# A change to a kernel

A Trainium2 kernel in raw Bass. Each change is traced through the code before it is run; then its result is given, and at the end why.

## The inputs

From the reference program:

~~~python
D_MODEL = 1024
BATCH = 1
SEQ = 512
DEPTH = 1
MOBA_HEADS = 8
MOBA_HEAD_DIM = 64
MOBA_BLOCK = 256
MOBA_TOPK = 3
MOBA_Q_CHUNK = 32
GLA_HEADS = 4
GLA_DK = D_MODEL // 2 // GLA_HEADS
GLA_DV = D_MODEL // GLA_HEADS
GLA_GATE_RANK = 16
GLA_GATE_TAU = 16.0
GLA_CHUNK = 64
T5_BUCKETS = 32
T5_MAX_DIST = 128
D_FF = 4 * D_MODEL
EPS = 1e-6
MOBA_WIDTH = MOBA_HEADS * MOBA_HEAD_DIM
GLA_K_WIDTH = GLA_HEADS * GLA_DK
GLA_V_WIDTH = GLA_HEADS * GLA_DV
IN_SPLIT_SIZES = (MOBA_WIDTH, MOBA_WIDTH, MOBA_WIDTH,
                  GLA_K_WIDTH, GLA_K_WIDTH, GLA_V_WIDTH, GLA_GATE_RANK, GLA_V_WIDTH,
                  D_MODEL, D_MODEL)
IN_SPLIT_POINTS = tuple(sum(IN_SPLIT_SIZES[:i + 1]) for i in range(len(IN_SPLIT_SIZES) - 1))
D_IN = sum(IN_SPLIT_SIZES)
DEPTH_2 = 2
FOX_HEADS = 8
FOX_HEAD_DIM = 64
FOX_WIDTH = FOX_HEADS * FOX_HEAD_DIM
RET_HEADS = 4
RET_HEAD_DIM = 128
RET_WIDTH = RET_HEADS * RET_HEAD_DIM
MIX_WIDTH = FOX_WIDTH + RET_WIDTH
D_FF_2 = 4 * D_MODEL
def setup_inputs(seed=0):
    out = dict(first_inputs(seed))
    for name, value in second_inputs(seed + 1).items():
        if name != "x":
            out[name + "_2"] = value
    return out
def setup_inputs(seed=0):
    import zlib
    import numpy as np
    out = dict(_drawn_inputs(seed))
    spreads = {}
    factors = {'moba_q_norm_g': 8.0,
     'moba_k_norm_g': 8.0,
     'gla_gate_bias': 3.581,
     'gla_out_norm_g': 3.25,
     'ret_gn_g_2': 8.0}
    for name, (base, spread) in spreads.items():
        noise = np.random.default_rng([zlib.crc32(name.encode()), seed]).standard_normal(out[name].shape)
        drawn = base * np.exp(spread * noise) if base else spread * noise
        out[name] = jnp.asarray(drawn.astype(out[name].dtype))
    for name, factor in factors.items():
        out[name] = (out[name] * factor).astype(out[name].dtype)
    return out
~~~

## The kernel

This version passes the check below. Parts that the changes do not touch are left out, as marked.

~~~python
from contextlib import ExitStack
import numpy as np
import concourse.bass as bass
from concourse import mybir
F32 = mybir.dt.float32
F32R = mybir.dt.float32r
BF16 = mybir.dt.bfloat16
U32 = mybir.dt.uint32
ALU = mybir.AluOpType
ACT = mybir.ActivationFunctionType
KB = 1024
S = 512
NEG = -1.0e30
C_ID, C_BLK, C_GM, C_CM, C_COS, C_SIN, C_DEC, C_OH, C_END = 0, 128, 256, 384, 512, 1024, 1536, 3584, 4224
V_G1, V_G2, V_MQ, V_MK, V_GB, V_GO, V_LN1G, V_LN1B, V_LN2G, V_LN2B, V_RG, V_BF, V_T5, V_END = (
    0, 8, 16, 17, 18, 22, 24, 40, 56, 72, 88, 96, 98, 106)
# ... lines 17 to 48 left out
    def __init__(self, handle):
        self.h, self.n = handle, 0
class Queue:
    def __init__(self, sem):
        self.sem, self.ops, self.seen = sem, [], {}
    def op(self, fn, *waits, sem=None, inc=1, signal=True):
        need = {}
        for s, v in flat(waits):
            if v > self.seen.get(s, 0):
                need[s] = max(need.get(s, 0), v)
        self.seen.update(need)
        s = (sem or self.sem) if signal else None
        if s:
            s.n += inc
        self.ops.append((list(need.items()), fn, s, inc))
        return (s, s.n) if s else None
    def run(self, eng):
        for need, fn, s, inc in self.ops:
# ... lines 67 to 69 left out
            if s:
                ins.then_inc(s.h, inc)
def build(nc, xT, w_in, gate_up, w_bm, w_bg, w_out, w_up, w_down, w_in2, w_out2, w_ff1, w_ff2,
          consts, params, out, vrev, cneg):
    ctx = ExitStack()
    with ctx:
        base = -(-nc.sbuf_base // 64) * 64
        def at(name, off_kb, shape, dt=F32):
            return nc.alloc_sbuf_tensor_at(name, shape, dt, offset=base + int(off_kb * KB))
        def sem(name):
            return Sem(ctx.enter_context(nc.semaphore(name)))
        PE, V, A, G, SP = (Queue(sem(n)) for n in ("s_pe", "s_dve", "s_act", "s_pool", "s_sp"))
        s_st = [sem(f"s_stage{i}") for i in range(2)]
        s_whi, s_wlo, s_wpe = sem("s_whi"), sem("s_wlo"), sem("s_wpe")
# ... lines 84 to 88 left out
        g0 = 112
        cst = at("cst", g0, [128, 256])
        ones = at("ones", g0 + 1, [128, 128])
        onec = at("onec", g0 + 1.5, [128, 128])
        onev = at("onev", g0 + 2, [128, 128])
        prm = at("prm", g0 + 2.5, [128, V_END])
# ... lines 95 to 99 left out
        rB = at("rB", g0 + 5, [128, S])
        tB = at("tB", g0 + 7, [128, S])
        accq = at("accq", g0 + 9, [128, S])
        g0 -= 1
        H = at("H", g0 + 12, [128, 8, S])
        ident, blk = cst[:, 0:128], cst[:, 128:256]
        epsc = rcol[:, 8:9]
        eps5 = rcol[:, 9:10]
        rtok = rcol[:, 0:4]
        banks = [ctx.enter_context(nc.psum_tensor(f"ps{i}", [128, 512], F32)) for i in range(8)]
        free = [None] * 8
        def done(*queues):
            return [(q.sem, q.sem.n) for q in queues]
        slabs, pieces = [], []
        def slab(src, k0, k1, c0, c1, kind):
# ... lines 115 to 120 left out
            slabs.append((v, nk, ncol))
            for j, c in enumerate(cuts):
                pieces.append((n, c, j == len(cuts) - 1))
        def cols(src, c0, c1, k0=0, k1=8):
            for c in range(c0, c1, 256):
                slab(src, k0, k1, c, min(c + 256, c1), "T")
# ... lines 127 to 130 left out
        cols(w_in, 0, 1024)
        values(w_in, 1024, 1536)
        cols(w_in, 3584, 3600)
        cols(w_in, 1536, 2560)
        values(w_in, 2560, 3584)
        cols(w_in, 3600, 4624)
        cols(w_in, 4624, 5648)
        cols(w_in, 5648, 6672)
        for c in (0, 512):
            slab(w_bm, 0, 4, c, c + 512, "B")
        cols(w_bg, 0, 1024)
        cols(w_out, 0, 1024)
        for g in range(4):
# ... lines 144 to 152 stand in the diff
            cols(w_out2[L], 0, 1024)
            for g in range(4):
                cols(w_ff1[L], 1024 * g, 1024 * g + 1024)
                cols(w_ff2[L], 0, 1024, 8 * g, 8 * g + 8)
        st_landed, st_free = {}, [None, None]
        w_tok, w_free = {}, [None] * 4
        state = {"slab": 0, "prep": 0, "use": 0, "bank": 0}
        def load_slab():
            n = state["slab"]
            if n == len(slabs):
                return
            state["slab"] += 1
            v, nk, ncol = slabs[n]
            dst = stage[n % 2][:, 0:nk * ncol].rearrange("p (k c) -> p k c", k=nk)
            st_landed[n] = SP.op(lambda e: e.dma_start(dst, v), st_free[n % 2], sem=s_st[n % 2], inc=16)
        def prepare():
            i = state["prep"]
            if i == len(pieces):
                return
            state["prep"] += 1
            n, (k0, k1, c0, c1), last = pieces[i]
            _, nk, ncol = slabs[n]
            src = stage[n % 2][:, 0:nk * ncol].rearrange("p (k c) -> p k c", k=nk)[:, k0:k1, c0:c1]
            size = (k1 - k0) * (c1 - c0)
            hi, lo = (w[i % 4][:, 0:size].rearrange("p (k c) -> p k c", k=k1 - k0) for w in (wh, wl))
            t_hi = A.op(lambda e: e.activation(hi, src, ACT.Copy), st_landed[n], w_free[i % 4], sem=s_whi)
            t_lo = V.op(lambda e: e.tensor_tensor(lo, src, hi.bitcast(F32), ALU.subtract),
                        st_landed[n], t_hi, w_free[i % 4], sem=s_wlo)
            w_tok[i] = (hi, lo, t_hi, t_lo)
# ... lines 182 to 203 stand in the diff
            state["bank"] += 1
            return b
        def gemm(x, nk, evac):
            i, w = piece()
            width = w[0].shape[2]
            for c0 in range(0, width, 128):
                m = min(128, width - c0)
                b = next_bank()
                o = banks[b][0:m, :]
                for k in range(nk):
                    t = product(o, w, k, slice(c0, c0 + m), x, k, k == 0, k == nk - 1, free[b] if k == 0 else None)
                    tick()
                free[b] = evac(o, t)
            w_free[i % 4] = x.free = t
        def gemm_pair(x, evac0, evac1, order=range(8), between=None):
            two = [(piece(), next_bank()) for _ in range(2)]
            for n, k in enumerate(order):
                for (i, w), b in two:
                    t = product(banks[b][:, :], w, k, slice(0, 128), x, k, n == 0, n == 7, free[b] if n == 0 else None)
                    if n == 7:
                        w_free[i % 4] = t
                        x.free = t
                        free[b] = t
                    tick()
            if between:
                between()
            for ((i, w), b), evac in zip(two, (evac0, evac1)):
                free[b] = evac(banks[b][:, :], free[b])
        def gemm_tok(x, evac):
            for q in range(4):
                i, (hi, lo, t_hi, t_lo) = piece()
                for b in range(4):
                    for k in range(2):
                        kk = 2 * q + k
                        sl = slice(128 * b, 128 * b + 128)
# ... lines 239 to 244 left out
                        t = PE.op(lambda e, k=k, kk=kk, sl=sl, o=o, lo=lo: e.matmul(o, x.hi[:, kk, sl], lo[:, k, :],
                                                                                    start=False, stop=(kk == 7)),
                                  t_lo, sem=s_wpe, signal=(k == 1))
# ... lines 248 to 253 left out
        background, pace = [], [0.0, 0.0]
# ... lines 255 to 271 left out
        def spaced(what, n):
            for f in what:
                for _ in range(n):
                    yield
                f()
# ... lines 277 to 279 left out
        def split(x, k, src, t_src, sc=None, after=None):
            hi, lo = x.hi[:, k, :], x.lo[:, k, :]
            if sc is None:
                t1 = A.op(lambda e: e.activation(hi, src, ACT.Copy), t_src, x.free, after)
                t2 = V.op(lambda e: e.tensor_tensor(lo, src, hi.bitcast(F32), ALU.subtract), t1, t_src, x.free, after)
            else:
                t1 = A.op(lambda e: e.activation(hi, src, ACT.Copy, scale=sc), t_src, x.free, after)
                t2 = V.op(lambda e: e.scalar_tensor_tensor(out=lo, in0=src, scalar=sc, in1=hi.bitcast(F32),
                                                           op0=ALU.mult, op1=ALU.subtract), t1, t_src, x.free, after)
            x.t[k] = [t1, t2]
            return [t1, t2]
        s_c = [sem(f"s_load{i}") for i in range(14)]
        xv = xT.rearrange("(k p) t -> p k t", p=128)
        def load_x(k):
            return SP.op(lambda e: e.dma_start(H[:, 2 * k:2 * k + 2, :], xv[:, 2 * k:2 * k + 2, :]),
                         sem=s_c[k], inc=16)
        t_prm = A.op(lambda e: e.dma_start(prm[:, :], params), sem=s_c[4], inc=16)
        t_x = [load_x(0)]
# ... lines 298 to 300 left out
        t_cst = A.op(lambda e: e.dma_start(cst[:, :], consts[:, 0:256]), sem=s_c[5], inc=16)
        cm2 = at("cm2", g0 + 72, [128, 256])
        t_cm2 = A.op(lambda e: e.dma_start(cm2[:, :], consts[:, 256:512]), sem=s_c[11], inc=16)
        oh = at("oh", g0 + 60, [33, 640])
        t_oh = A.op(lambda e: e.dma_start(oh[:, :], consts[0:33, C_OH:C_OH + 640]), sem=s_c[6], inc=16)
        gup = at("gup", g0 + 92, [16, 512])
        t_gup = A.op(lambda e: e.dma_start(gup[:, :], gate_up), sem=s_c[7], inc=16)
# ... lines 308 to 321 left out
        sq = [at("sq0", g0 + 76, [128, S]), at("sq1", g0 + 78, [128, S])]
        def stats(t_in, src, get, tiles, bank, scaled, eps, dst, extra=None):
            t_acc = None
            for n, k in enumerate(tiles):
                s = sq[n % 2]
                t_s = A.op(lambda e, k=k, s=s: e.activation(s[:, :], get(k), ACT.Square), t_in[k], sq_free[n % 2])
                t_m = PE.op(lambda e, s=s, n=n: e.matmul(banks[bank][:, :], scaled, s[:, :], start=(n == 0),
                                                    stop=(n == len(tiles) - 1)), t_s, free[bank] if n == 0 else None,
                            t_const)
                sq_free[n % 2] = t_m
            t = A.op(lambda e: e.activation(tB[:, :], banks[bank][:, :], ACT.Ln, bias=eps), t_m, rb_free[0])
            free[bank] = t
            t = A.op(lambda e: e.activation(dst, tB[:, :], ACT.Exp, scale=-0.5), t, extra)
            rb_free[0] = t
            return t
        sq_free, rb_free = [None, None], [None]
        t_acc = None
# ... lines 339 to 348 left out
        def rms_scale(t_acc, rb_use=None):
            t_m = PE.op(lambda e: e.matmul(banks[4][:, :], onec[:, :], accq[:, :], start=True, stop=True),
                        t_acc, free[4], t_const)
            t = A.op(lambda e: e.activation(tB[:, :], banks[4][:, :], ACT.Ln, bias=epsc), t_m, rb_free[0], t_const)
            free[4] = t
            t = A.op(lambda e: e.activation(rB[:, :], tB[:, :], ACT.Exp, scale=-0.5), t, rb_use)
            rb_free[0] = t
            t_rB[:] = [t]
        t_rB, t_rtok = [], []
# ... lines 358 to 374 left out
        def t5_bias():
# ... lines 376 to 384 left out
            t = SP.op(lambda e: e.dma_start(vrev, many), t, sem=s_c[8], inc=16)
            src = bass.AP(tensor=vrev.tensor, offset=vrev.offset + 127, ap=[[639, 128], [128 * 640, 8], [1, S]])
            return SP.op(lambda e: e.dma_start(E[:, :, :], src), t, t_xread, sem=s_c[9], inc=16)
# ... lines 388 to 485 left out
            def ev(o, t):
                t_qk[j] = to_sb(qk[:, j, :], t_rB)(o, t)
                return t_qk[j]
            return ev
        gemm_pair(P, ev_qk(0), ev_qk(1), between=first_scale)
# ... lines 491 to 518 left out
        pace[0] = 0.56
# ... lines 520 to 522 left out
            def ev(o, t, j=j):
                t_gqk[j] = to_sb(gqk[:, j, :], t_rB)(o, t)
                return t_gqk[j]
# ... lines 526 to 537 left out
        on = at("on", g0 + 60, [128, 8, S])
# ... lines 539 to 557 left out
        def gla():
            last = [tg0, tg1]
            for hd in range(4):
# ... lines 561 to 601 left out
                for n in range(7):
# ... lines 603 to 609 left out
                    else:
                        t_s = V.op(lambda e, n=n, b=b: e.scalar_tensor_tensor(
# ... lines 612 to 617 left out
                for vh in range(2):
# ... lines 619 to 634 left out
                    last = [t_l, t_o]
# ... lines 636 to 647 left out
                for vh in range(2):
                    o = on[:, 2 * hd + vh, :]
                    t2 = V.op(lambda e, o=o, vh=vh: e.scalar_tensor_tensor(
# ... lines 651 to 653 left out
                last = [last, t2, t_s, t_at]
                yield
        background.append(gla())
        pace[0] = 0.62
        t_go, t_gm = [None] * 8, [None] * 8
        for j in range(8):
            def ev(o, t, j=j):
                t_go[j] = V.op(lambda e: e.tensor_tensor(go[:, j, :], o, rB[:, :], ALU.mult), t, t_rB, t_moba)
                return t_go[j]
            gemm(P, 8, ev)
        for j in range(8):
            def ev(o, t, j=j):
                t_gm[j] = V.op(lambda e: e.tensor_tensor(gm[:, j, :], o, rB[:, :], ALU.mult), t, t_rB, t_moba)
                return t_gm[j]
# ... lines 668 to 684 left out
        background.append(spaced([lambda j=j: gate_output(j) for j in range(8)], 3))
        background.append(spaced([lambda j=j: sigmoid_of(gm, j, t_gm) for j in range(8)], 3))
        pace[0] = 1.0
        for j in range(8):
            def ev(o, t, j=j):
                t_gg[j] = V.op(lambda e: e.tensor_tensor(gh[:, j, :], o, rB[:, :], ALU.mult), t, t_gla)
                return t_gg[j]
# ... lines 692 to 694 left out
        background.append(spaced([lambda j=j: sigmoid_of(gg, j, t_gg) for j in range(8)], 1))
        background.append(spaced([lambda j=j: split(P, j, go[:, j, :], t_go[j]) for j in range(8)], 2))
        xr = at("xr", g0 + 60, [128, 8, S])
        t_x = SP.op(lambda e: e.dma_start(xr[:, :, :], xv),
                    done(PE, V, A), sem=s_c[10], inc=16)
        jj = [0]
        def ev_bm(o, t):
            j = jj[0]
            jj[0] += 1
            t_gm[j] = V.op(lambda e: e.tensor_tensor(gm[:, j, :], o, gm[:, j, :], ALU.mult), t, t_gm[j])
            return t_gm[j]
        for _ in range(4):
            gemm(Q, 4, ev_bm)
        finish_background()
        for j in range(8):
            def ev(o, t, j=j):
                t1 = V.op(lambda e: e.tensor_tensor(gg[:, j, :], o, gg[:, j, :], ALU.mult), t, t_gg[j])
                t2 = V.op(lambda e: e.tensor_tensor(gg[:, j, :], gg[:, j, :], gm[:, j, :], ALU.add), t1, t_gm[j])
                t_gg[j] = t2
                return t1
            gemm(P, 8, ev)
            split(Q, j, gg[:, j, :], t_gg[j])
        t_h = [None] * 8
        t_acc = None
        for j in range(8):
            def ev(o, t, j=j):
                t_h[j] = V.op(lambda e: e.tensor_tensor(H[:, j, :], o, xr[:, j, :], ALU.add), t, t_x, Q.t[j])
                return t_h[j]
            gemm(Q, 8, ev)
            split(P, j, H[:, j, :], t_h[j], prm[:, V_G2 + j:V_G2 + j + 1])
            s = sq[j % 2]
            t_s = A.op(lambda e, j=j, s=s: e.activation(s[:, :], H[:, j, :], ACT.Square), t_h[j], sq_free[j % 2])
            if j == 0:
                t_acc = V.op(lambda e: e.tensor_copy(accq[:, :], sq[0][:, :]), t_s, done(PE))
# ... lines 729 to 755 stand in the diff
                                out=H[:, j, :], in0=H[:, j, :], scalar=first, in1=o, op0=ALU.mult, op1=ALU.add),
                                t, t_h[j])
                        else:
                            t_h[j] = V.op(lambda e: e.tensor_tensor(H[:, j, :], H[:, j, :], o, ALU.add), t, t_h[j])
                        return t_h[j]
# ... lines 761 to 792 stand in the diff
        PT = [at(f"x_PT", g0 + 60, [128, 4, S])]
        Cb = [at(f"x_Cb{i}", g0 + 68 + 2 * i, [128, S]) for i in range(2)]
        bi = [at(f"x_bi{i}", g0 + 72 + 2 * i, [128, S]) for i in range(2)]
        rqk = at(f"x_rqk", g0 + 80, [128, 6, S])
        rqk2 = at(f"x_rqk2", 96 + 8 + 4, [128, 2, S])
        rv = at(f"x_rv", 80 + 8, [128, 4, S])
        tab = at(f"x_tab", 96 + 8, [128, 2, S])
        cs = at(f"x_cs", g0 + 92, [8, S])
        ra = at(f"x_ra", g0 + 76, [128, S])
        rb = at(f"x_rb", g0 + 78, [128, S])
        dec = at(f"x_dec", g0 + 28, [128, 4, S])
        IT = at(f"x_IT", g0 + 36, [128, 4, S])
        rg = at(f"x_rg", g0 + 44, [128, 4, S])
        yr = at(f"x_yr", g0 + 52, [128, 4, S])
        sg = at(f"x_sg", g0 + 60, [128, 4, S])
        wk = at(f"x_wk", g0 + 68, [128, S])
        for L in range(2):
# ... lines 810 to 829 stand in the diff
            def ev_fl(o, t, L=L):
                t3, t2 = log_sigmoid(o, prm[0:8, V_BF + L:V_BF + L + 1], 8, t, t_ph, t_ph, lsg, lsb)
                box.append(t3)
                return t2
            gemm(P, 8, ev_fl)
            one8 = pS[2][0:8, :]
            t1 = V.op(lambda e: e.memset(one8, 1.0), t_ph)
# ... lines 837 to 842 stand in the diff
            t_cq = V.op(lambda e: e.tensor_copy(stat[:, 96:128], banks[6][:, 0:32]), t1)
            free[6] = t_cq
            pS_free[:], PT_free[:] = [t_cn, t_cn, t_c, t_c], [t_ph, t_ph]
            bias_read[:] = [t_ph, t_ph]
            t_Cb = {}
            cb_read = [None] * 8
            def load_cb(h, L=L):
                src = cneg[L][h:h + 1, :]
                t_Cb[h] = SP.op(lambda e: e.dma_start(Cb[h % 2][:, :], bass.AP(
                    tensor=src.tensor, offset=src.offset, ap=[[0, 128], [1, S]])),
                    t_cn, cb_read[h - 2] if h >= 2 else None, sem=s_cb[h % 2], inc=16)
            load_cb(0)
            load_cb(1)
            def fox_bias(h, i):
# ... lines 857 to 860 left out
                t = G.op(lambda e: e.tensor_scalar(bi[n % 2][:, 0:w], Cb[h % 2][:, 0:w],
                                                   stat[:, 96 + 8 * i + h:97 + 8 * i + h], None, ALU.add),
# ... lines 863 to 866 left out
            def fox_done(j, o, t):
                t1 = A.op(lambda e: e.activation(Q.hi[:, j, :], o, ACT.Copy), t, Q.free)
                t2 = V.op(lambda e: e.tensor_tensor(Q.lo[:, j, :], o, Q.hi[:, j, :].bitcast(F32), ALU.subtract), t1)
# ... lines 870 to 877 left out
            t_r = [None] * 8
            r_free = [t_ph]
            def rdst(j):
                return rqk[:, j, :] if j < 6 else rqk2[:, j - 6, :]
            for j in range(8):
                def ev(o, t, j=j):
                    sc = 1.0 if j < 4 else float(128 ** -0.5)
                    t1 = V.op(lambda e: e.scalar_tensor_tensor(out=ra[:, :], in0=o, scalar=sc, in1=tab[:, 0, :],
                                                               op0=ALU.mult, op1=ALU.mult), t, t_tab, r_free[0])
                    t2 = V.op(lambda e: e.scalar_tensor_tensor(out=rb[0:64, :], in0=o[64:128, :], scalar=sc,
                                                               in1=tab[64:128, 1, :], op0=ALU.mult, op1=ALU.mult),
                              r_free[0])
                    t3 = V.op(lambda e: e.scalar_tensor_tensor(out=rb[64:128, :], in0=o[0:64, :], scalar=sc,
                                                               in1=tab[0:64, 1, :], op0=ALU.mult, op1=ALU.mult))
                    t_r[j] = V.op(lambda e: e.tensor_tensor(rdst(j), ra[:, :], rb[:, :], ALU.add), t1, t3, t_c, Q.free)
                    r_free[0] = t_r[j]
                    return t3
                gemm(P, 8, ev)
            t_rv = [None] * 4
            def ev_rv(b, o, t):
                t_rv[b] = V.op(lambda e: e.tensor_copy(rv[:, b, :], o), t, Q.free)
                return t_rv[b]
            gemm_tok(P, ev_rv)
            finish_background()
            t_fox = [Q.t[3], PT_free, pS_free, free[4:8], bias_read]
# ... lines 903 to 910 stand in the diff
                        w = S - 128 * j
                        b = 4 + j % 2
                        t = PE.op(lambda e, h=h, j=j, b=b, w=w: e.matmul(
                            banks[b][:, 0:w], rdst(4 + h)[:, 128 * j:128 * j + 128], rdst(h)[:, 128 * j:S],
                            start=True, stop=True), t_r[h], t_r[4 + h], free[b])
                        t = V.op(lambda e, h=h, j=j, b=b, w=w: e.tensor_tensor(
                            IT[:, j, 0:w], banks[b][:, 0:w], dec[:, h, 0:w], ALU.mult), t, t_dec, it_free)
# ... lines 918 to 924 stand in the diff
                            banks[6][:, 128 * j:S], rv[:, j, 128 * h:128 * h + 128], IT[:, j, 0:w],
                            start=(j == 0), stop=(j == 3)), t_it, t_rv, free[6])
# ... lines 927 to 956 stand in the diff
                    t_rg[j] = A.op(lambda e: e.activation(rg[:, j, :], o, ACT.Copy), t, t_fox)
                    return t_rg[j]
                gemm(P, 8, ev)
            finish_background()
            t_ret = done(PE, V)
            ts = A.op(lambda e: e.activation(sg[:, :, :], rg[:, :, :], ACT.Sigmoid), t_rg, t_fox)
            for j in range(4):
# ... lines 964 to 992 stand in the diff
        @block.scalar
        def _(e):
            A.run(e)
        @block.vector
        def _(e):
            V.run(e)
        @block.tensor
        def _(e):
            PE.run(e)
def kernel(**inputs):
# ... lines 1003 to 1009 left out
    prm = _np.zeros((128, V_END), _np.float32)
    prm[:, V_G1:V_G1 + 8] = column(a["norm1_g"][0])
    prm[:, V_G2:V_G2 + 8] = column(a["norm2_g"][0])
    for at, name in ((V_MQ, "moba_q_norm_g"), (V_MK, "moba_k_norm_g")):
        prm[0:64, at] = a[name][0]
        prm[64:128, at] = a[name][0]
    prm[:, V_GB:V_GB + 4] = column(a["gla_gate_bias"][0])
    prm[:, V_GO:V_GO + 2] = column(a["gla_out_norm_g"][0])
    for at, name in ((V_LN1G, "ln1_g_2"), (V_LN1B, "ln1_b_2"), (V_LN2G, "ln2_g_2"), (V_LN2B, "ln2_b_2")):
# ... lines 1019 to 1041 left out
~~~

## The check

Each version is built for the chip and then run in the instruction-level simulator with its race detector on. The run must end, and the outputs must be finite and agree with the reference within bounds. A version can fail by a data race, a semaphore race, a deadlock, NaN or inf, wrong values, a read of memory that it has not written, or a refusal by the build. The simulator fills memory that was never written with NaN and refuses most reads of bytes that still belong to an earlier tile.

## Change 1, to the kernel above

~~~diff
--- before.py
+++ after.py
@@ -144,9 +144,10 @@
             cols(w_up, 1024 * g, 1024 * g + 1024)
             cols(w_down, 0, 1024, 8 * g, 8 * g + 8)
         for L in range(2):
-            cols(w_in2[L], 0, 1024)
+            cols(w_in2[L], 0, 256)
+            cols(w_in2[L], 1536, 1544)
+            cols(w_in2[L], 256, 1024)
             values(w_in2[L], 1024, 1536)
-            cols(w_in2[L], 1536, 1544)
             cols(w_in2[L], 1544, 2568)
             values(w_in2[L], 2568, 3080)
             cols(w_in2[L], 3080, 3592)
@@ -182,22 +183,22 @@
             if last:
                 st_free[n % 2] = [t_hi, t_lo]
                 load_slab()
-        def piece():
+        def piece(ahead=3):
             i = state["use"]
             state["use"] += 1
-            while state["prep"] < min(i + 3, len(pieces)):
+            while state["prep"] < min(i + ahead, len(pieces)):
                 prepare()
             return i, w_tok[i]
         class Act:
             def __init__(self, hi, lo):
                 self.hi, self.lo, self.t, self.free = hi, lo, [None] * 8, None
         P, Q = Act(Phi, Plo), Act(Qhi, Qlo)
-        def product(o, w, k, c, x, kx, first, last, *waits):
+        def product(o, w, k, c, x, kx, first, last, *waits, tok=slice(0, S), t_x=None):
             hi, lo, t_hi, t_lo = w
-            PE.op(lambda e: e.matmul(o, hi[:, k, c], x.hi[:, kx, :], start=first, stop=False),
-                  t_hi, x.t[kx], list(waits), signal=False)
-            PE.op(lambda e: e.matmul(o, hi[:, k, c], x.lo[:, kx, :], start=False, stop=False), signal=False)
-            return PE.op(lambda e: e.matmul(o, lo[:, k, c], x.hi[:, kx, :], start=False, stop=last),
+            PE.op(lambda e: e.matmul(o, hi[:, k, c], x.hi[:, kx, tok], start=first, stop=False),
+                  t_hi, t_x or x.t[kx], list(waits), signal=False)
+            PE.op(lambda e: e.matmul(o, hi[:, k, c], x.lo[:, kx, tok], start=False, stop=False), signal=False)
+            return PE.op(lambda e: e.matmul(o, lo[:, k, c], x.hi[:, kx, tok], start=False, stop=last),
                          t_lo, sem=s_wpe, signal=last)
         def next_bank():
             b = state["bank"] % 4
@@ -729,27 +730,29 @@
             else:
                 t_acc = V.op(lambda e, s=s: e.tensor_tensor(accq[:, :], accq[:, :], s[:, :], ALU.add), t_s, t_acc)
             sq_free[j % 2] = t_acc
-        rms_scale(t_acc, done(V))
         rl = [at("rl0", g0 + 28, [128, S]), at("rl1", g0 + 30, [128, S])]
         fq2 = [at("f0", g0 + 32, [128, S]), at("f1", g0 + 34, [128, S])]
-        def ff(scale_tok, first, t_h):
+        def hidden(scale_tok=None):
             t_start = done(PE, V, A)
             rl_free, f_free = [t_start, t_start], [t_start, t_start]
+            def up(j, o, t):
+                r, f = rl[j % 2], fq2[j % 2]
+                if scale_tok is None:
+                    t_r = A.op(lambda e: e.activation(r[:, :], o, ACT.Relu), t, rl_free[j % 2])
+                else:
+                    t_r = V.op(lambda e: e.scalar_tensor_tensor(out=r[:, :], in0=o, scalar=0.0, in1=rB[:, :],
+                                                                op0=ALU.max, op1=ALU.mult),
+                               t, scale_tok, rl_free[j % 2])
+                t = A.op(lambda e: e.activation(f[:, :], r[:, :], ACT.Square), t_r, f_free[j % 2])
+                rl_free[j % 2] = t
+                f_free[j % 2] = split(Q, j, f[:, :], t)
+                return t_r
+            return up
+        def ff(up, first):
             for g in range(4):
-                for j in range(8):
-                    r, f = rl[j % 2], fq2[j % 2]
-                    def ev(o, t, j=j, r=r):
-                        if scale_tok:
-                            return V.op(lambda e: e.scalar_tensor_tensor(out=r[:, :], in0=o, scalar=0.0, in1=rB[:, :],
-                                                                         op0=ALU.max, op1=ALU.mult),
-                                        t, scale_tok, rl_free[j % 2])
-                        return A.op(lambda e: e.activation(r[:, :], o, ACT.Relu), t, rl_free[j % 2])
-                    box = []
-                    gemm(P, 8, lambda o, t: box.append(ev(o, t)) or box[0])
-                    t = A.op(lambda e, r=r, f=f: e.activation(f[:, :], r[:, :], ACT.Square), box[0], f_free[j % 2])
-                    rl_free[j % 2] = t
-                    f_free[j % 2] = split(Q, j, f[:, :], t)
-                for j in range(8):
+                for j in range(2 if g == 0 else 0, 8):
+                    gemm(P, 8, lambda o, t, j=j: up(j, o, t))
+                for j in range(6 if g == 3 else 8):
                     def ev(o, t, j=j, g=g):
                         if first and g == 0:
                             t_h[j] = V.op(lambda e: e.scalar_tensor_tensor(
@@ -761,32 +764,180 @@
                     gemm(Q, 8, ev)
                     if g == 3:
                         yield j
-        for j in ff(t_rB, None, t_h):
+        up1 = hidden(t_rB)
+        gemm_pair(P, lambda o, t: up1(0, o, t), lambda o, t: up1(1, o, t), between=lambda: rms_scale(t_acc, done(V)))
+        for j in ff(up1, None):
+            split(P, j, H[:, j, :], t_h[j])
+        for j in (6, 7):
+            def ev(o, t, j=j):
+                t_h[j] = V.op(lambda e: e.tensor_tensor(H[:, j, :], H[:, j, :], o, ALU.add), t, t_h[j])
+                return t_h[j]
+            gemm(Q, 8, ev)
             split(P, j, H[:, j, :], t_h[j])
         alpha = float(4 ** 0.25)
         d8 = at("d8", g0 + 36, [128, 8, S])
-        def add_mean(j, t):
-            if j == 0:
-                return V.op(lambda e: e.tensor_copy(accq[:, :], H[:, 0, :]), t, done(PE))
-            return V.op(lambda e: e.tensor_tensor(accq[:, :], accq[:, :], H[:, j, :], ALU.add), t)
-        def layernorm(t_h, t_acc, vg, vb, last):
-            t_mu = PE.op(lambda e: e.matmul(banks[4][:, :], onec[:, :], accq[:, :], start=True, stop=True),
-                         t_acc, free[4])
-            td = []
-            d8_free, rb_use = done(PE, V, A), done(V)
+        acc2 = at("acc2", g0 + 70, [128, S])
+        cB = at("cB", g0 + 72, [128, S])
+        muB = at("muB", g0 + 74, [128, S])
+        qB = at("qB", g0 + 52, [128, S])
+        halves = (slice(0, 256), slice(256, 512))
+        class Norm:
+            def __init__(self):
+                self.start = done(PE, V, A)
+                self.acc = self.acc2 = self.t_c = None
+                self.pending, self.n, self.d = [], 0, [self.start] * 8
+            def tile(self, j):
+                if j == 0:
+                    self.acc = V.op(lambda e: e.tensor_copy(accq[:, :], H[:, 0, :]), t_h[0], self.start)
+                else:
+                    self.acc = V.op(lambda e: e.tensor_tensor(accq[:, :], accq[:, :], H[:, j, :], ALU.add),
+                                    t_h[j], self.acc)
+                if j == 1:
+                    background.append(spaced([self.centre], 3))
+                    pace[0] = 1.0
+                for k in {3: (0, 1), 4: (2, 3), 5: (4, 5)}.get(j, ()):
+                    self.deviate(k, slice(0, S))
+            def centre(self):
+                t = PE.op(lambda e: e.matmul(banks[4][:, :], onec[:, :], accq[:, :], start=True, stop=True),
+                          self.acc, free[4])
+                self.t_c = free[4] = A.op(lambda e: e.activation(cB[:, :], banks[4][:, :], ACT.Copy, scale=4.0),
+                                          t, self.start)
+                self.acc = [self.acc, t]
+            def deviate(self, k, sl):
+                t = V.op(lambda e: e.tensor_tensor(d8[:, k, sl], H[:, k, sl], cB[:, sl], ALU.subtract),
+                         t_h[k], self.t_c, self.start)
+                self.d[k] = [self.d[k], t]
+                if k == 0:
+                    self.acc2 = A.op(lambda e: e.activation(acc2[:, sl], d8[:, k, sl], ACT.Square), t, self.start)
+                    self.d[k] = self.acc2
+                    return
+                s = sq[k % 2]
+                t = A.op(lambda e: e.activation(s[:, sl], d8[:, k, sl], ACT.Square), t, sq_free[k % 2])
+                self.d[k] = t
+                self.pending.append((k, sl, s, t))
+                if len(self.pending) > 1:
+                    self.add()
+            def add(self):
+                k, sl, s, t = self.pending.pop(0)
+                self.acc2 = V.op(lambda e: e.tensor_tensor(acc2[:, sl], acc2[:, sl], s[:, sl], ALU.add), t, self.acc2)
+                sq_free[k % 2] = self.acc2
+            def late(self, j, sl):
+                self.acc = V.op(lambda e: e.tensor_tensor(accq[:, sl], accq[:, sl], H[:, j, sl], ALU.add),
+                                t_h[j], self.acc)
+                self.deviate(j, sl)
+            def mean(self, sl):
+                t = PE.op(lambda e: e.matmul(banks[4][:, sl], onec[:, :], accq[:, sl], start=True, stop=True),
+                          self.acc, free[4])
+                t_m = A.op(lambda e: e.activation(muB[:, sl], banks[4][:, sl], ACT.Copy), t, self.start)
+                free[4] = t_m
+                t = V.op(lambda e: e.tensor_tensor(qB[:, sl], muB[:, sl], cB[:, sl], ALU.subtract), t_m, self.start)
+                self.q = A.op(lambda e: e.activation(qB[:, sl], qB[:, sl], ACT.Square), t)
+                for k in range(8):
+                    q = V if k < 3 else G
+                    self.d[k] = q.op(lambda e, k=k: e.tensor_tensor(d8[:, k, sl], H[:, k, sl], muB[:, sl],
+                                                                    ALU.subtract), t_m, t_h[k], self.d[k])
+            def scale(self, sl):
+                t = PE.op(lambda e: e.matmul(banks[5][:, sl], onec[:, :], acc2[:, sl], start=True, stop=True),
+                          self.acc2, free[5])
+                t = V.op(lambda e: e.tensor_tensor(qB[:, sl], banks[5][:, sl], qB[:, sl], ALU.subtract), t, self.q)
+                free[5] = t
+                t = A.op(lambda e: e.activation(tB[:, sl], qB[:, sl], ACT.Ln, bias=eps5), t, rb_free[0])
+                self.r = A.op(lambda e: e.activation(rB[:, sl], tB[:, sl], ACT.Exp, scale=-0.5), t, self.start)
+            def finish(self, k, sl, vg, vb, keep):
+                g, b = prm[:, vg + k:vg + k + 1], prm[:, vb + k:vb + k + 1]
+                t1 = V.op(lambda e: e.tensor_tensor(d8[:, k, sl], d8[:, k, sl], rB[:, sl], ALU.mult),
+                          self.r, self.d[k])
+                th = A.op(lambda e: e.activation(H[:, k, sl], d8[:, k, sl], ACT.Identity, bias=b, scale=g),
+                          t1, self.d[k])
+                if keep:
+                    t2 = A.op(lambda e: e.activation(P.hi[:, k, sl], d8[:, k, sl], ACT.Identity, bias=b, scale=g),
+                              P.free)
+                    t3 = V.op(lambda e: e.tensor_tensor(P.lo[:, k, sl], H[:, k, sl], P.hi[:, k, sl].bitcast(F32),
+                                                        ALU.subtract), th, t2)
+                    return th, [t2, t3]
+                return th, th
+        def last_pair(norm, scale, vg, vb, nxt, out_half=None):
+            two = [(piece(), (next_bank(), 6 + p)) for p in range(2)]
+            def part(p, hf, ks):
+                sl = halves[hf]
+                (i, w), b = two[p][0], two[p][1][hf]
+                for k in ks:
+                    t = product(banks[b][:, sl], w, k, slice(0, 128), Q, k, k == 0, k == 7, free[b], tok=sl)
+                if ks[-1] != 7:
+                    return
+                j = 6 + p
+                if scale:
+                    t1 = V.op(lambda e: e.scalar_tensor_tensor(out=H[:, j, sl], in0=H[:, j, sl], scalar=scale,
+                                                               in1=banks[b][:, sl], op0=ALU.mult, op1=ALU.add),
+                              t, t_h[j])
+                else:
+                    t1 = V.op(lambda e: e.tensor_tensor(H[:, j, sl], H[:, j, sl], banks[b][:, sl], ALU.add),
+                              t, t_h[j])
+                t_h[j] = [t_h[j], t1]
+                free[b] = t1
+                if hf:
+                    w_free[i % 4] = Q.free = t
+                norm.late(j, sl)
+            A_, B_ = halves
+            part(0, 0, range(8))
+            part(1, 0, range(8))
+            norm.add()
+            part(0, 1, range(4))
+            norm.mean(A_)
+            part(0, 1, (4, 5))
+            norm.scale(A_)
+            r_a, d_a = norm.r, list(norm.d)
+            norm.d = [None] * 8
+            part(0, 1, (6, 7))
+            part(1, 1, range(8))
+            def burst_a(ks):
+                keep_d, keep_r = norm.d, norm.r
+                norm.d, norm.r = d_a, r_a
+                for k in ks:
+                    t_f, t = norm.finish(k, A_, vg, vb, nxt is not None)
+                    sub_a[k], fin_a[k] = t, t_f
+                norm.d, norm.r = keep_d, keep_r
+            sub_a, fin_a, sub_b, fin_b = {}, {}, {}, {}
+            burst_a((0, 1, 2, 3))
+            norm.add()
+            if nxt:
+                two = [(piece(1), next_bank()) for _ in range(2)]
+            def head(hf, ks, sub):
+                sl = halves[hf]
+                for k in ks:
+                    for (i, w), b in two:
+                        t = product(banks[b][:, sl], w, k, slice(0, 128), P, k, k == 0, k == 7, free[b],
+                                    tok=sl, t_x=sub[k])
+                        if k == 7 and hf:
+                            w_free[i % 4] = P.free = t
+                            free[b] = t
+            if nxt:
+                head(0, (0, 1), sub_a)
+            norm.mean(B_)
+            burst_a((4, 5))
+            if nxt:
+                head(0, (2, 3), sub_a)
+            norm.scale(B_)
+            burst_a((6, 7))
+            if nxt:
+                head(0, (4, 5, 6, 7), sub_a)
+            else:
+                out_half(0, fin_a)
             for k in range(8):
-                td.append(V.op(lambda e, k=k: e.tensor_tensor(d8[:, k, :], H[:, k, :], banks[4][:, :], ALU.subtract),
-                               t_mu, t_h[k], d8_free))
-            free[4] = td[-1]
-            t_r = stats(td, None, lambda k: d8[:, k, :], list(range(8)), 5, onec[:, :], eps5, rB[:, :], rb_use)
+                fin_b[k], sub_b[k] = norm.finish(k, B_, vg, vb, nxt is not None)
+                if k in (2, 5):
+                    prepare()
+                if nxt is None:
+                    out_half(1, fin_b, k)
             for k in range(8):
-                t1 = V.op(lambda e, k=k: e.tensor_tensor(d8[:, k, :], d8[:, k, :], rB[:, :], ALU.mult), t_r, td[k])
-                g, b = prm[:, vg + k:vg + k + 1], prm[:, vb + k:vb + k + 1]
-                t_h[k] = A.op(lambda e, k=k, g=g, b=b: e.activation(H[:, k, :], d8[:, k, :], ACT.Identity, bias=b,
-                                                                    scale=g), t1, td[k])
-                if not last:
-                    split(P, k, H[:, k, :], t_h[k])
-            return [t_h[7]]
+                t_h[k] = [fin_a[k], fin_b[k]]
+                P.t[k] = [sub_a[k], sub_b[k]]
+            rb_free[0] = norm.r
+            sq_free[:] = [norm.acc2, norm.acc2]
+            if nxt:
+                head(1, range(8), sub_b)
+                for (_, b), ev in zip(two, nxt):
+                    free[b] = ev(banks[b][:, :], free[b])
         fqk = at(f"x_fqk", g0 + 28, [128, 8, S])
         fv = at(f"x_fv", g0 + 44, [128, 4, S])
         pS = [at(f"x_pS{i}", g0 + 52 + 2 * i, [128, S]) for i in range(4)]
@@ -810,20 +961,22 @@
             t_ph = done(V, A, PE)
             s_l = [sem(f"s_L{L}_{i}") for i in range(5)]
             s_cb = [sem(f"s_cb{L}_{i}") for i in range(2)]
-            t_tab = SP.op(lambda e: e.dma_start(tab[:, :, :], consts[:, C_COS:C_COS + 1024].rearrange(
-                "p (a t) -> p a t", a=2)), Q.free, sem=s_l[0], inc=16)
             t_f = [None] * 8
-            for j in range(8):
-                def ev(o, t, j=j):
+            def ev_fqk(j):
+                def ev(o, t):
                     sc = 0.125 if j < 4 else 1.0
                     t_f[j] = A.op(lambda e: e.activation(fqk[:, j, :], o, ACT.Copy, scale=sc), t, t_ph)
                     return t_f[j]
-                gemm(P, 8, ev)
-            t_fv = [None] * 4
-            def ev_fv(b, o, t):
-                t_fv[b] = V.op(lambda e: e.tensor_copy(fv[:, b, :], o), t, t_ph)
-                return t_fv[b]
-            gemm_tok(P, ev_fv)
+                return ev
+            if L == 0:
+                t_ph = done(V, A, PE)
+                gemm_pair(P, ev_fqk(0), ev_fqk(1))
+            else:
+                t_ph = done(V, A, PE)
+                last_pair(norm, None, V_LN2G, V_LN2B, (ev_fqk(0), ev_fqk(1)))
+                t_ph = done(V, A, PE)
+            t_tab = SP.op(lambda e: e.dma_start(tab[:, :, :], consts[:, C_COS:C_COS + 1024].rearrange(
+                "p (a t) -> p a t", a=2)), Q.free, sem=s_l[0], inc=16)
             lsg = pS[0][0:8, :]
             lsb = pS[1][0:8, :]
             box = []
@@ -837,6 +990,13 @@
             t_c = V.op(lambda e: e.tensor_tensor_scan(cs[:, :], one8, lsg, 0.0, ALU.mult, ALU.add), t1, box[0])
             t1 = V.op(lambda e: e.tensor_scalar(lsb, cs[:, :], -1.0, None, ALU.mult), t_c)
             t_cn = SP.op(lambda e, L=L: e.dma_start(cneg[L], lsb), t1, sem=s_l[1], inc=16)
+            for j in range(2, 8):
+                gemm(P, 8, ev_fqk(j))
+            t_fv = [None] * 4
+            def ev_fv(b, o, t):
+                t_fv[b] = V.op(lambda e: e.tensor_copy(fv[:, b, :], o), t, t_ph)
+                return t_fv[b]
+            gemm_tok(P, ev_fv)
             for i in range(4):
                 t1 = PE.op(lambda e, i=i: e.transpose(banks[6][:, 8 * i:8 * i + 8], cs[:, 128 * i:128 * i + 128],
                                                       ident[0:8, 0:8]), t_c, free[6])
@@ -903,8 +1063,25 @@
             t_dec = SP.op(lambda e: e.dma_start(dec[:, :, :], consts[:, C_DEC:C_DEC + 2048].rearrange(
                 "p (a t) -> p a t", a=4)), t_fox, sem=s_l[2], inc=16)
             t_y = [None] * 4
+            def normed(h, t_o):
+                t = PE.op(lambda e: e.matmul(banks[7][:, :], ones[:, :], yr[:, h, :], start=True, stop=True),
+                          t_o, free[7])
+                t_d = V.op(lambda e: e.scalar_tensor_tensor(
+                    out=yr[:, h, :], in0=banks[7][:, :], scalar=-1.0 / 128, in1=yr[:, h, :],
+                    op0=ALU.mult, op1=ALU.add), t)
+                free[7] = t_d
+                t = A.op(lambda e: e.activation(wk[:, :], yr[:, h, :], ACT.Square), t_d, t_fox, t_y[h - 1] if h else None)
+                yield
+                t = PE.op(lambda e: e.matmul(banks[7][:, :], ones[:, :], wk[:, :], start=True, stop=True), t, free[7])
+                t = A.op(lambda e: e.activation(wk[:, :], banks[7][:, :], ACT.Ln, bias=eps5, scale=1.0 / 128), t)
+                free[7] = t
+                yield
+                t = A.op(lambda e: e.activation(wk[:, :], wk[:, :], ACT.Exp, scale=-0.5), t)
+                gain = prm[:, V_RG + 4 * L + h:V_RG + 4 * L + h + 1]
+                t_y[h] = V.op(lambda e: e.scalar_tensor_tensor(
+                    out=yr[:, h, :], in0=yr[:, h, :], scalar=gain, in1=wk[:, :], op0=ALU.mult, op1=ALU.mult), t, t_d)
             def retention():
-                it_free, w_free2 = t_fox, t_fox
+                it_free, norm = t_fox, iter(())
                 for h in range(4):
                     t_it = []
                     for j in range(4):
@@ -918,7 +1095,10 @@
                         free[b] = t
                         t_it.append(t)
                         if j % 2:
+                            next(norm, None)
                             yield
+                    next(norm, None)
+                    yield
                     for j in range(4):
                         w = S - 128 * j
                         t = PE.op(lambda e, h=h, j=j, w=w: e.matmul(
@@ -927,30 +1107,13 @@
                     it_free = t
                     t_o = A.op(lambda e, h=h: e.activation(yr[:, h, :], banks[6][:, :], ACT.Copy), t, t_fox)
                     free[6] = t_o
+                    norm = normed(h, t_o)
                     yield
-                    t = PE.op(lambda e, h=h: e.matmul(banks[7][:, :], ones[:, :], yr[:, h, :], start=True, stop=True),
-                              t_o, free[7])
+                for _ in norm:
                     yield
-                    t = V.op(lambda e, h=h: e.scalar_tensor_tensor(
-                        out=yr[:, h, :], in0=banks[7][:, :], scalar=-1.0 / 128, in1=yr[:, h, :],
-                        op0=ALU.mult, op1=ALU.add), t)
-                    free[7] = t
-                    t_d = t
-                    t = A.op(lambda e, h=h: e.activation(wk[:, :], yr[:, h, :], ACT.Square), t, w_free2)
-                    yield
-                    t = PE.op(lambda e: e.matmul(banks[7][:, :], ones[:, :], wk[:, :], start=True, stop=True),
-                              t, free[7])
-                    t = A.op(lambda e: e.activation(wk[:, :], banks[7][:, :], ACT.Ln, bias=eps5, scale=1.0 / 128), t)
-                    free[7] = t
-                    t = A.op(lambda e: e.activation(wk[:, :], wk[:, :], ACT.Exp, scale=-0.5), t)
-                    gain = prm[:, V_RG + 4 * L + h:V_RG + 4 * L + h + 1]
-                    t_y[h] = V.op(lambda e, h=h, gain=gain: e.scalar_tensor_tensor(
-                        out=yr[:, h, :], in0=yr[:, h, :], scalar=gain, in1=wk[:, :], op0=ALU.mult, op1=ALU.mult),
-                        t, t_d)
-                    w_free2 = t_y[h]
                     yield
             background.append(retention())
-            pace[0] = 1.0
+            pace[0] = 0.7
             t_rg = [None] * 4
             for j in range(4):
                 def ev(o, t, j=j):
@@ -964,29 +1127,44 @@
                 t = V.op(lambda e, j=j: e.tensor_tensor(sg[:, j, :], sg[:, j, :], rg[:, j, :], ALU.mult), ts)
                 t = V.op(lambda e, j=j: e.tensor_tensor(sg[:, j, :], sg[:, j, :], yr[:, j, :], ALU.mult), t, t_y[j])
                 split(Q, 4 + j, sg[:, j, :], t, after=t_ret)
-            for j in range(8):
-                def ev(o, t, j=j):
+            def ev_out(j):
+                def ev(o, t):
                     t_h[j] = V.op(lambda e: e.scalar_tensor_tensor(out=H[:, j, :], in0=H[:, j, :], scalar=alpha, in1=o,
                                                                    op0=ALU.mult, op1=ALU.add), t, t_h[j])
                     return t_h[j]
-                gemm(Q, 8, ev)
-                acc_t = add_mean(j, t_h[j])
+                return ev
+            gemm_pair(Q, ev_out(0), ev_out(1))
             sq_free[:] = [done(PE, V), done(PE, V)]
-            layernorm(t_h, acc_t, V_LN1G + 8 * L, V_LN1B + 8 * L, False)
-            for j in ff(None, alpha, t_h):
-                acc_t = add_mean(j, t_h[j])
-            layernorm(t_h, acc_t, V_LN2G + 8 * L, V_LN2B + 8 * L, L == 1)
+            norm = Norm()
+            norm.tile(0)
+            norm.tile(1)
+            for j in range(2, 6):
+                gemm(Q, 8, ev_out(j))
+                norm.tile(j)
+            up = hidden()
+            last_pair(norm, alpha, V_LN1G + 8 * L, V_LN1B + 8 * L,
+                      (lambda o, t: up(0, o, t), lambda o, t: up(1, o, t)))
+            norm = None
+            for j in ff(up, alpha):
+                if norm is None:
+                    sq_free[:] = [done(PE, V), done(PE, V)]
+                    norm = Norm()
+                norm.tile(j)
         s_out = sem("s_out")
-        for k in range(4):
-            t = SP.op(lambda e, k=k: e.dma_start(out.rearrange("(k p) t -> p k t", p=128)[:, 2 * k:2 * k + 2, :],
-                                                 H[:, 2 * k:2 * k + 2, :]), t_h[2 * k + 1], t_h[2 * k],
-                      sem=s_out, inc=16)
+        ov = out.rearrange("(k p) t -> p k t", p=128)
+        def out_half(hf, fin, k=None):
+            ks = (0, 4) if k is None else (k - 1,) if k % 2 else ()
+            n = 4 if k is None else 2
+            for k0 in ks:
+                SP.op(lambda e, k0=k0: e.dma_start(ov[:, k0:k0 + n, halves[hf]], H[:, k0:k0 + n, halves[hf]]),
+                      [fin[j] for j in range(k0, k0 + n)], sem=s_out, inc=16)
+        last_pair(norm, None, V_LN2G + 8, V_LN2B + 8, None, out_half)
         assert state["use"] == len(pieces)
         block = ctx.enter_context(nc.Block())
         @block.sync
         def _(e):
             SP.run(e)
-            e.wait_ge(s_out.h, 64)
+            e.wait_ge(s_out.h, s_out.n)
         @block.gpsimd
         def _(e):
             G.run(e)
~~~

### Trace

1. The diff in order.
 - Slab order: `w_in2[L]` becomes 0:256, 1536:1544, 256:1024, then values.
 - `piece(ahead=3)`, and `product` with `tok` and `t_x`.
 - `ff` is split into `hidden`/`up`/`ff`. `rms_scale` moves into `between`, and tiles 6 and 7 leave the g == 3 loop.
 - `layernorm` becomes `Norm`, with new buffers `acc2` (g0+70), `cB` (72), `muB` (74), `qB` (52) and banks 4 and 5.
 - `last_pair` runs half-width products in banks 6 and 7 and feeds the next pair through `head`.
 - The layer loop reorders q/k, forget gate, cumsum and values, and `t_tab` moves.
 - `normed` takes over part of `retention`.
 - Output goes out by halves, and the final wait is `s_out.n`.

2. Does each consumer meet its own weights? At L=0 `gemm_pair` takes the two pieces of 0:256, `ev_fl` takes the 8-wide piece, j=2..7 take six pieces of 256:1024, and `gemm_tok` takes four value pieces. In `ff`, two up pieces are consumed beforehand, hence `range(2 if g == 0 else 0, 8)`. At g=3 six down pieces go in the loop and two in `last_pair`. The L=1 `head` takes 0:256 of `w_in2[1]`. The sequence agrees.

3. Can `prepare` overwrite a live weight slot? Let `last_pair` take pieces i and i+1; preparation reaches i+4 exclusive. `piece(1)` for i+2 and i+3 prepares nothing more. The `prepare()` calls at k=2 and k=5 fill i+4 and i+5, which are slots i%4 and (i+1)%4. Both `w_free` entries were set by `w_free[i % 4] = Q.free = t` in `part(0,1,(6,7))` and `part(1,1,...)`, emitted earlier. Slots of i+2 and i+3 are freed by `head(1, ...)` before the next `piece()`. Closed.

4. PSUM groups. Could two halves of one output clear each other's bits? In `part`, half 0 uses `next_bank()` and half 1 uses bank 6 or 7, so the open groups sit in separate banks. `head` puts both halves in one bank, but half 0 has reached k=7 before half 1 starts. The Trainium skill's PSUM page says the first matmul's flag clears bits of the whole bank, not data, so the finished half survives. The two head banks differ from the two part banks, since four `next_bank()` calls rotate over 0..3. Bank 4 is rewritten only after `free[4]`, bank 5 after `free[5]`.

5. Is `cB` written before `deviate` reads it? `tile(1)` appends `spaced([self.centre], 3)` at pace 1.0; four steps are needed. Full-width `gemm` calls for j=2 and j=3 give 16 ticks before `tile(3)`. The body of `tick` is left out, but its pacing would have to fall below a quarter to miss. `self.acc = [self.acc, t]` makes the next add into `accq` wait for the PE read. Scale 4.0 on a 1/1024 sum of two tiles is the mean over 256 features; the shift is removed by `banks[5] - qB`, with qB = (mu-c)².

6. The `pending` list by hand. `tile(3)`: k=0 starts `acc2`, k=1 waits in the list. `tile(4)`: adds 1 and 2. `tile(5)`: adds 3 and 4, leaving 5. `late(6,A)` adds 5, `late(7,A)` adds 6A, `norm.add()` adds 7A. Half B: 6B, then 7B through the second `norm.add()`. No pop from an empty list. Buffer `sq[1]` for 7A waits `sq_free[1]` = add of 5, and for 7B waits add of 7A. Sound.

7. `norm.d = [None] * 8` drops tokens; does `mean(B_)` then overwrite `d8[k,B]` under ScalarE's Square of the full row? For k=0..2 VectorE, and for k=3..5 GpSimd, already waited for those Squares in `mean(A_)`, because the saved `self.d[k]` was passed there to the same queue. For k=6 and 7 the reset precedes `part(0,1,(6,7))`, so `late` refills `d[6]` and `d[7]`. Closed by the earlier waits on the same queues.

8. GpSimd is absent from `done(PE, V, A)`. Its `d8` writes and `muB` reads precede `finish`, where VectorE waits `self.d[k]`; VectorE's later count therefore covers GpSimd. Its `bi` and `Cb` traffic is consumed by later engines before `Norm.start`. GpSimd's new operands `d8`, `H`, `muB` are all SBUF.

9. `finish`: `th` waits t1; `t2` waits `P.free` and follows on ScalarE, which has already waited for t1. `t3` waits th and t2, so `P.lo` inherits `P.free`. `head` passes `t_x=sub[k]`, both tokens. Half B of P is written while half A is read; the bytes are disjoint. `rB` half B does the same beside `burst_a`, which restores `r_a` and `d_a`.

10. Overlap at L=1: `fqk` covers g0+28..44 and `d8` g0+36..52. Evacuations 0 and 1 within `last_pair` write only 28..32, the old `rl` slots covered by the `t_ph` taken before. Tiles 2..7 use the `t_ph` taken afterwards, which includes the last reads of `d8`. `qB` under `pS[0]` is covered likewise. `hidden()`'s start before `last_pair` covers `dec` at 28..36. `tab` waits `Q.free`, now the last half-B product.

11. `rms_scale` in `between`: `up1` receives the list `t_rB`, refilled by `t_rB[:] = [t]` before the evacuations run. Fresh token, right order.

12. `normed`: two yields, and per head three `next` calls (j=1, j=3, after the loop), so `t_y[h-1]` exists before head h writes `wk`. The final `for _ in norm` drains head 3. `Exp` waits `Ln`, and bank 7 is guarded by `free[7]`.

13. Hang and output. Every token names an operation emitted earlier, so in-order queues cannot form a cycle. Output issues 2 + 4 DMAs: 96, equal to `s_out.n`, a wait for the full total. `n`, `hf` and `k0` are bound per call.

14. Nothing followed to a failure. The riskiest new access is `mean(B_)` writing `d8` with cleared tokens; `self.d[k]` waited on in `mean(A_)` by the same queues closes it. The remaining doubt lies in the left-out pacing lines. A pass is forecast.

Verdict before the run: it passes the check (chance of passing: 82 in 100).

### Result

The version passed the check.

## Why change 1 passed

A near version failed with a data race:

~~~text
RaceCondition: Single-core race (core 0)
WRITE(H_76) without proper synchronization with prior op READ(H_76) that updates s_out to 16, but this WRITE only waited on s_out >= 0. The prior op is SDMA packets on HWDGE queue of SP (qSPDynamicHW) engines 0,1,2,3,4,5,6,7,8,9,10,11,12,13,14,15 (#200 on engine 0).
Prior Instruction I-715 :  SP DMACopy wait:S[s_act]>=858 out=[dt.float32@out_T_set+262144:[[512, 128], [65536, 4], [1, 256]]] in=[dt.float32@H_76_set+2048:[[4096, 128], [512, 4], [1, 256]]] queue=qSPDynamicHW mode=Copy oob_is_err=True cce_op=AluOpType.bypass single_packet=False ant_dge_precooked=True  update:S[s_out]+=16
[cut]
~~~

From that version to this one:

~~~diff
--- before.py
+++ after.py
@@ -1157,5 +1157,5 @@
             n = 4 if k is None else 2
             for k0 in ks:
-                SP.op(lambda e: e.dma_start(ov[:, k0:k0 + n, halves[hf]], H[:, k0:k0 + n, halves[hf]]),
+                SP.op(lambda e, k0=k0: e.dma_start(ov[:, k0:k0 + n, halves[hf]], H[:, k0:k0 + n, halves[hf]]),
                       [fin[j] for j in range(k0, k0 + n)], sem=s_out, inc=16)
         last_pair(norm, None, V_LN2G + 8, V_LN2B + 8, None, out_half)
~~~

The place where the near version broke is `out_half`. `SP.op` only stores the lambda; `Queue.run` calls it later, after `for k0 in ks` has ended. For half 0, `ks` is `(0, 4)`. The wait list `[fin[j] for j in range(k0, k0 + n)]` is evaluated at once, trip by trip, but the addresses are evaluated late. `lambda e, k0=k0` freezes 0 and 4, so each DMA reads the tiles whose `fin` tokens it waited for.

Without the default, both half-0 DMAs use `k0` = 4. The near version's message shows this for the first of them, the one that takes `s_out` to 16. I-715 reads `H_76_set+2048` (4 × 512, tile 4) with four tiles of 256 columns, and writes `out_T_set+262144` (4 × 128 × 512). It waits only `s_act` >= 858, likely the tokens of tiles 0 to 3. The unnamed WRITE is likely the `ACT.Identity` write of a tile from 4 to 7 in a later `burst_a`, which nothing orders against that read. Rows of tiles 0 to 3, half 0, would also stay unwritten (not run). Half 1 has at most one trip per call, so it was safe in both versions.

The deciding rule is Python's late binding of a loop variable; code and message together show it. In this version `mean(B_)`, after `norm.d = [None] * 8`, is kept right by the same queues' earlier waits in `mean(A_)` for tiles 0 to 5, and by `late` refilling tiles 6 and 7.

On a chip. No chip run of this version is shown, and a pass in the simulator leaves that open.

The trace in hindsight. The forecast was right. The deciding place, step 13, got one line and a false reason: "`n`, `hf` and `k0` are bound per call". `n` and `hf` are, but `k0` takes two values, 0 and 4, within the half-0 call; the default `k0=k0` binds it per trip. Its count holds: 2 + 4 DMAs, 6 × 16 = 96. Step 2 is also inexact: it sends the last two down pieces at g=3 to `last_pair`, but after `ff(up1, None)` the plain `gemm(Q, 8, ev)` loop over `(6, 7)` takes them; the piece count is the same. Step 7 correctly closes the cleared tokens, and step 6's pending list recounts correctly. Step 5 rested on the left-out `tick` body and step 8 partly on left-out `bi` and `Cb` lines; the run met no fault in either in the simulator.

To carry over. Where a change queues lambdas inside a loop for a later run, check that every loop variable used in the body is frozen, by a default argument or as a parameter of a function called in the loop. The waits, computed at once, must cover the tiles that the addresses computed late name, for instance by their own tokens or by the same queue's earlier waits.
